# Attention band-mask operands replicated on both partition halves, so that each half's mask matmul uses its own 64 rows of the PE array

A Trainium2 kernel in raw Bass, reviewed for correctness before it was run.

## The reference

~~~python
import jax, jax.numpy as jnp
from jax import lax
import numpy as np
D_MODEL = 1024
BATCH = 1
SEQ = 1024
DEPTH = 1
DEC_BATCH = 8
DEC_SEQ = 16
PAST_LEN = 128
CHUNK = 64
WINDOW = 128
W_CHUNKS = WINDOW // CHUNK
HEAD_DIM = 64
N_HEADS = D_MODEL // HEAD_DIM
N_KV_HEADS = 4
GROUP = N_HEADS // N_KV_HEADS
Q_DIM = N_HEADS * HEAD_DIM
KV_DIM = N_KV_HEADS * HEAD_DIM
D_CONV = D_MODEL
CONV_W = 3
D_FF = ((8 * D_MODEL // 3 + 255) // 256) * 256
EPS = 1e-6
NEG_INF = -1e30
SCALE = HEAD_DIM ** -0.5
SPLITS = list(np.cumsum([D_CONV, D_CONV, D_CONV, Q_DIM, KV_DIM, KV_DIM, D_MODEL]))
IN_COLS = 3 * D_CONV + Q_DIM + 2 * KV_DIM + 2 * D_MODEL
kernel_name = "hybrid_shortconv_swa_sink_stream_step"
def rms_norm(x, w):
    xf = x.astype(jnp.float32)
    y = xf * lax.rsqrt(jnp.mean(xf * xf, axis=-1, keepdims=True) + EPS)
    return (y * w.astype(jnp.float32)).astype(x.dtype)
def mixer_inputs(x, norm_w, w_in, q_norm_w, k_norm_w):
    b, t = x.shape[:2]
    xn = rms_norm(x, norm_w)
    h, gb, gc, q, k, v, g_conv, g_attn = jnp.split(xn @ w_in, SPLITS, axis=-1)
    q = rms_norm(q.reshape(b, t, N_KV_HEADS, GROUP, HEAD_DIM), q_norm_w)
    k = rms_norm(k.reshape(b, t, N_KV_HEADS, HEAD_DIM), k_norm_w)
    v = v.reshape(b, t, N_KV_HEADS, HEAD_DIM)
    u = gc * h
    return u, gb, q, k, v, g_conv, g_attn
def causal_conv(u, prefix, w):
    t = u.shape[1]
    up = jnp.concatenate([prefix, u], axis=1)
    y = w[0] * up[:, 0:t] + w[1] * up[:, 1:t + 1] + w[2] * up[:, 2:t + 2]
    return y, up[:, -(CONV_W - 1):]
def sink_attention(q, k, v, valid, sinks):
    s = jnp.einsum('bcqhgd,bckhd->bchgqk', q, k).astype(jnp.float32) * SCALE
    s = jnp.where(valid, s, NEG_INF)
    sink = jnp.broadcast_to(sinks.astype(jnp.float32).reshape(N_KV_HEADS, GROUP)[None, None, :, :, None, None],
                            s.shape[:-1] + (1,))
    p = jax.nn.softmax(jnp.concatenate([s, sink], axis=-1), axis=-1)[..., :-1]
    return jnp.einsum('bchgqk,bckhd->bcqhgd', p.astype(v.dtype), v)
def window_attention_prompt(q, k, v, sinks):
    b, t = q.shape[:2]
    nc = t // CHUNK
    qc = q.reshape(b, nc, CHUNK, N_KV_HEADS, GROUP, HEAD_DIM)
    def band(a):
        ac = a.reshape(b, nc, CHUNK, N_KV_HEADS, HEAD_DIM)
        ap = jnp.pad(ac, ((0, 0), (W_CHUNKS, 0), (0, 0), (0, 0), (0, 0)))
        return jnp.concatenate([ap[:, j:j + nc] for j in range(W_CHUNKS + 1)], axis=2)
    kb, vb = band(k), band(v)
    chunk_idx = jnp.arange(nc)[:, None]
    src_off = jnp.repeat(jnp.arange(W_CHUNKS + 1), CHUNK)[None, :]
    valid = (chunk_idx + src_off - W_CHUNKS >= 0)[None, :, None, None, None, :]
    o = sink_attention(qc, kb, vb, valid, sinks)
    return o.reshape(b, t, Q_DIM)
def window_attention_sample(q, k, v, cache_k, cache_v, sinks):
    b, t = q.shape[:2]
    kk = jnp.concatenate([cache_k, k], axis=1)[:, None]
    vv = jnp.concatenate([cache_v, v], axis=1)[:, None]
    o = sink_attention(q[:, None], kk, vv, jnp.ones((), dtype=bool), sinks)
    return o[:, 0].reshape(b, t, Q_DIM)
def block_output(x, y_conv, y_attn, g_conv, g_attn, w_out, norm_ffn_w, w_gate, w_up, w_down):
    merged = jax.nn.sigmoid(g_conv) * y_conv + jax.nn.sigmoid(g_attn) * y_attn
    x = x + merged @ w_out
    xn = rms_norm(x, norm_ffn_w)
    return x + (jax.nn.silu(xn @ w_gate) * (xn @ w_up)) @ w_down
def setup_inputs(seed: int = 0) -> dict:
    key = jax.random.key(seed)
    ks = jax.random.split(key, 18)
    f32 = jnp.float32
    cache_len = min(WINDOW, PAST_LEN)
    nrm = lambda k, shape, s: jax.random.normal(k, shape, f32) * s
    return {
        "x_prompt": nrm(ks[0], (BATCH, SEQ, D_MODEL), 1.0),
        "x_sample": nrm(ks[1], (DEC_BATCH, DEC_SEQ, D_MODEL), 1.0),
        "state_conv": nrm(ks[2], (DEPTH, DEC_BATCH, CONV_W - 1, D_CONV), 1.0),
        "cache_k": nrm(ks[3], (DEPTH, DEC_BATCH, cache_len, N_KV_HEADS, HEAD_DIM), 1.0),
        "cache_v": nrm(ks[4], (DEPTH, DEC_BATCH, cache_len, N_KV_HEADS, HEAD_DIM), 1.0),
        "norm_mix_w": 1.0 + nrm(ks[5], (DEPTH, D_MODEL), 0.02),
        "w_in": nrm(ks[6], (DEPTH, D_MODEL, IN_COLS), D_MODEL ** -0.5),
        "conv_w": nrm(ks[7], (DEPTH, CONV_W, D_CONV), CONV_W ** -0.5),
        "q_norm_w": 1.0 + nrm(ks[8], (DEPTH, HEAD_DIM), 0.02),
        "k_norm_w": 1.0 + nrm(ks[9], (DEPTH, HEAD_DIM), 0.02),
        "sinks": nrm(ks[10], (DEPTH, N_HEADS), 0.5),
        "w_out": nrm(ks[11], (DEPTH, D_MODEL, D_MODEL), D_MODEL ** -0.5),
        "norm_ffn_w": 1.0 + nrm(ks[12], (DEPTH, D_MODEL), 0.02),
        "w_gate": nrm(ks[13], (DEPTH, D_MODEL, D_FF), D_MODEL ** -0.5),
        "w_up": nrm(ks[14], (DEPTH, D_MODEL, D_FF), D_MODEL ** -0.5),
        "w_down": nrm(ks[15], (DEPTH, D_FF, D_MODEL), D_FF ** -0.5),
    }
def reference(x_prompt, x_sample, state_conv, cache_k, cache_v, norm_mix_w, w_in, conv_w,
              q_norm_w, k_norm_w, sinks, w_out, norm_ffn_w, w_gate, w_up, w_down):
    yp, ys = x_prompt, x_sample
    conv_p, k_p, v_p, conv_s, k_s, v_s = [], [], [], [], [], []
    for l in range(DEPTH):
        u, gb, q, k, v, g_c, g_a = mixer_inputs(yp, norm_mix_w[l], w_in[l], q_norm_w[l], k_norm_w[l])
        zero_prefix = jnp.zeros((u.shape[0], CONV_W - 1, D_CONV), u.dtype)
        cy, ctail = causal_conv(u, zero_prefix, conv_w[l])
        ay = window_attention_prompt(q, k, v, sinks[l])
        yp = block_output(yp, gb * cy, ay, g_c, g_a, w_out[l], norm_ffn_w[l], w_gate[l], w_up[l], w_down[l])
        conv_p.append(ctail)
        k_p.append(k[:, -WINDOW:])
        v_p.append(v[:, -WINDOW:])
        u, gb, q, k, v, g_c, g_a = mixer_inputs(ys, norm_mix_w[l], w_in[l], q_norm_w[l], k_norm_w[l])
        cy, ctail = causal_conv(u, state_conv[l].astype(u.dtype), conv_w[l])
        ay = window_attention_sample(q, k, v, cache_k[l].astype(k.dtype), cache_v[l].astype(v.dtype), sinks[l])
        ys = block_output(ys, gb * cy, ay, g_c, g_a, w_out[l], norm_ffn_w[l], w_gate[l], w_up[l], w_down[l])
        conv_s.append(ctail)
        k_s.append(k)
        v_s.append(v)
    return (yp, ys, jnp.stack(conv_p), jnp.stack(k_p), jnp.stack(v_p),
            jnp.stack(conv_s), jnp.stack(k_s), jnp.stack(v_s))
_drawn_inputs = setup_inputs
def setup_inputs(seed=0):
    import zlib
    import numpy as np
    out = dict(_drawn_inputs(seed))
    spreads = {}
    factors = {'q_norm_w': 8.0, 'sinks': 64.0, 'norm_ffn_w': 4.287}
    for name, (base, spread) in spreads.items():
        noise = np.random.default_rng([zlib.crc32(name.encode()), seed]).standard_normal(out[name].shape)
        drawn = base * np.exp(spread * noise) if base else spread * noise
        out[name] = __import__('jax').numpy.asarray(drawn.astype(out[name].dtype))
    for name, factor in factors.items():
        out[name] = (out[name] * factor).astype(out[name].dtype)
    return out
~~~

## The kernel before

This version passed the check below.

Parts that the change does not touch are left out, as marked.

~~~python
from contextlib import ExitStack
import numpy as np
import concourse.bass as bass
from concourse import mybir
F32, F32R, BF16 = mybir.dt.float32, mybir.dt.float32r, mybir.dt.bfloat16
ALU = mybir.AluOpType
ACT = mybir.ActivationFunctionType
AX_X = mybir.AxisListType.X
P = 128
D = 1024
SEQ = 1024
DEC_B, DEC_T = 8, 16
TOK = SEQ + DEC_B * DEC_T
NT = TOK // P
NG = 3
G = TOK // NG
KT = D // P
HD = 64
NH, NKV = D // HD, 4
NV = NKV * HD
D_FF = 2816
FC = 256
NCH = D_FF // FC
EPS = 1e-6
NEG = -1e30
H_OFF, B_OFF, C_OFF, Q_OFF = 0, D, 2 * D, 3 * D
K_OFF = 4 * D
V_OFF = K_OFF + NKV * HD
GC_OFF = V_OFF + NKV * HD
GA_OFF = GC_OFF + D
UP0 = 2 + SEQ
UW = UP0 + DEC_B * (2 + DEC_T)
SLAB = KT * P
V_LATE = 4
Q_SLAB = 4
PAIR_SLAB = 12
OUT_SLAB = 52
FEAT = 2
Q_FEAT, PAIR_FEAT, OUT_FEAT = Q_SLAB - FEAT, PAIR_SLAB - FEAT, OUT_SLAB - FEAT
FFN_SLAB = 60
STEPS = 8
SLOTS = 3 * STEPS
PASSES = ((0, 0), (0, 1), (1, 0))
DU = 5
XW_TILES = 6
LEAD = 3
LAST_ROWS = [(hf, t - LEAD * hf) for t in range(NT + LEAD) for hf in range(2) if 0 <= t - LEAD * hf < NT]
LAST_POS = {ht: n for n, ht in enumerate(LAST_ROWS)}
LAST_BASE = 6 * NT
def norm_bank(ph, t, h):
    if ph == 0:
        return 5 + (2 * t + h) % 3
    return (2 * t + h) % 3 if t < 7 else (5, 6, 7, 3)[2 * (t - 7) + h]
def turn_bank(x):
    return (x + 2) % NG
class Slab:
    def __init__(self, first, per=0, i=0):
        self.n = first + per * i
        self.slot = first % 2
        self.turn = first // 2 + (per // 2) * i
def build(nc, io):
    ctx = ExitStack()
    with ctx:
        def sb(name, shape, dt=F32):
            return ctx.enter_context(nc.sbuf_tensor(name, shape, dt))
        def sem(name):
            return ctx.enter_context(nc.semaphore(name))
        def overlay(name, nbytes, *groups):
            out = []
            for group in groups:
                with ExitStack() as inner:
                    out.append([inner.enter_context(nc.sbuf_tensor(n, s, d)) for n, s, d in group])
            ctx.enter_context(nc.sbuf_tensor(name, [P, nbytes // 4], F32))
            return out
        xs = [sb("x_hi", [P, KT, TOK], F32R), sb("x_lo", [P, KT, TOK], F32R)]
        ([O], [xn_f, scratch_f, wbc_f, Gt, Ht]) = overlay(
            "o_space", KT * TOK * 4,
            [("O", [P, KT, TOK], F32)],
            [("xn_f", [P, 2, D], F32), ("scratch_f", [P, D], F32), ("wbc_f", [P, D], F32),
             ("silu_gate", [P, 2, TOK], F32), ("ffn_h", [P, 2, G], F32)])
        ([X], [V, kT, q_hi, k_hi, vst, ck, cv, ks, ksmp, vsmp, qs, mask, window, halves, ones_row]) = overlay(
            "x_space", NT * D * 4,
            [("X", [P, NT, D], F32)],
            [("V", [P, NT + 1, NKV * HD], F32), ("kT", [P, 2, P + TOK], F32),
             ("q_hi", [P, 2, 4, P], F32R), ("k_hi", [P, 2, 2 * P], F32R), ("v_stage", [P, 2, 2, P], F32),
             ("cache_k_rows", [P, 2, P], F32), ("cache_v_rows", [P, 2, P], F32), ("cache_kT", [P, 2, P], F32),
             ("sample_kT", [P, P], F32), ("sample_v", [P, P], F32), ("q_sample", [P, 2, 2, 4, DEC_T], F32),
             ("mask", [2, 3, 2 * P], BF16), ("window", [1, 2 * P - DEC_T], BF16),
             ("halves", [2, P], BF16), ("ones_row", [1, P], BF16)])
        act_bytes = 2 * 2 * TOK * 4
        ([xn_p, scratch_p, wbc_p, blockones], [Pb, PT, sqst, sqs, q_lo, k_lo], [act0]) = overlay(
            "act0_space", act_bytes,
            [("xn_p", [P, 2, D], F32), ("scratch_p", [P, D], F32), ("wbc_p", [P, D], F32), ("blockones", [P, P], F32)],
            [("probs", [P, 2, 4, 2 * P], F32), ("probsT", [P, 2, 4, P], F32), ("q_sq", [P, 4, P], F32),
             ("q_sample_sq", [P, 2, 4, DEC_T], F32),
             ("q_lo", [P, 4, P], F32R), ("k_lo", [P, 2 * P], F32R)],
            [("act0", [P, 2, 2, TOK], F32R)])
        ([A, U, S, k_full], [act1]) = overlay(
            "act1_space", act_bytes,
            [("branch", [P, 2, TOK], F32), ("u", [P, UW], F32), ("gate", [P, 2, G], F32), ("k_full", [P, 2 * P], F32)],
            [("act1", [P, 2, 2, TOK], F32R)])
        acts = [act0, act1]
        raw = [sb(f"w_raw{i}", [P, SLAB]) for i in range(2)]
        ws = [[sb(f"w_hi{i}", [P, SLAB], F32R), sb(f"w_lo{i}", [P, SLAB], F32R)] for i in range(2)]
        ident = sb("ident", [P, P])
        ones2 = sb("ones2", [P, 2])
        ones1 = sb("ones1", [P, 1])
        tails = sb("tails", [P, KT, 2 + 2 * DEC_B])
        stT = sb("stT", [P, DEC_B, 2, KT])
        cwT = sb("cwT", [P, 3, KT])
        qnw = sb("qnw", [P, 1])
        knw = sb("knw", [P, 1])
        eps = sb("eps", [P, 1])
        sinkb = sb("sinkb", [P, NH])
        sinkS = sb("sinkS", [P, 2])
        neghalf = sb("neghalf", [P, 9])
        ss = sb("ss", [P, NT])
        sd = sb("sd", [P, NT])
        rms = sb("rms", [P, NT])
        ms = sb("ms", [P, 2, 9])
        rs = sb("rs", [P, 2, 9])
        soft = sb("soft", [P, 9, 4])
        kr = A[:, 0, :].rearrange("p (r g) -> p r g", r=NG)
        kout = A[:, 1, 0:4 * P].rearrange("p (t c) -> p t c", t=2)
        rows_st, rows_cw = A[:, 1, 4 * P:5 * P], A[0:24, 1, 5 * P:6 * P]
        tout = U[0:2 + 2 * DEC_B, 0:D]
        banks = ctx.enter_context(nc.psum_tensor("banks", [P, 8, 512], F32))
        scores = banks[:, 3:5, :].rearrange("p b (h k) -> p (b h) k", k=2 * P)
        const_in = sem("const_in")
        x_in = [sem(f"x_in{t}") for t in range(NT)]
        raw_in = [sem("raw_in0"), sem("raw_in1")]
        cache_in = [sem("cache_in0"), sem("cache_in1")]
        wbc_in = sem("wbc_in")
        consts_made = sem("consts_made")
        w_hi, w_lo = sem("w_hi_ready"), sem("w_lo_ready")
        sq_done, sd_done, rms_done, xn_ready = sem("sq_done"), sem("sd_done"), sem("rms_done"), sem("xn_ready")
        xw_ready = sem("xw_ready")
        nT_done, norm_hi, norm_lo = sem("nT_done"), sem("norm_hi"), sem("norm_lo")
        gemm_ready = sem("gemm_ready")
        bank_free = [sem(f"bank_free{g}") for g in range(NG)]
        smallT, small_done = sem("smallT"), sem("small_done")
        v_ready, v_half_used, v_done = sem("v_ready"), sem("v_half_used"), sem("v_done")
        k_ms, k_sd, k_rs = sem("k_ms"), sem("k_sd"), sem("k_rs")
        kt_ready, kout_done = sem("kt_ready"), sem("kout_done")
        pads_done, masks_done = sem("pads_done"), sem("masks_done")
        qs_staged, sq_staged, k_step = sem("qs_staged"), sem("sq_staged"), sem("k_step")
        qk_staged, v_staged = sem("qk_staged"), sem("v_staged")
        s0_done, s0_used, rs_ready = sem("s0_done"), sem("s0_used"), sem("rs_ready")
        s1_done, s2_done, s3_done = sem("scores_done"), sem("probsT_done"), sem("pv_done")
        soft_done, exp_done, p_ready = sem("soft_done"), sem("exp_done"), sem("p_ready")
        pt_ready, o_done = sem("pt_ready"), sem("o_done")
# ... lines 152 to 235 left out
            def gate_up(first, per, i, c):
                for b in range(2):
                    cols(Slab(first + 2 * b, per, i), w_gate, c * FC + b * P)
                    cols(Slab(first + 2 * b + 1, per, i), w_up, c * FC + b * P)
            def down(first, per, i, c):
                for hf in range(2):
                    rows(Slab(first + hf, per, i), w_down, 2 * c, hf)
            gate_up(FFN_SLAB, 0, 0, 0)
            with sp.Fori(0, (NCH - 1) // 2) as i:
                gate_up(FFN_SLAB + 4, 12, i, 2 * i + 1)
                down(FFN_SLAB + 8, 12, i, 2 * i)
                gate_up(FFN_SLAB + 10, 12, i, 2 * i + 2)
                down(FFN_SLAB + 14, 12, i, 2 * i + 1)
            down(FFN_SLAB + 64, 0, 0, NCH - 1)
            for hf in range(2):
                for t in range(NT):
                    sp.wait_ge(d_free, NT * (8 + 2 * (NCH - 1) + hf) + t + 1)
                    dst = yp[t] if t < NT - 1 else ysm
                    sp.dma_start(dst[:, hf * 512:(hf + 1) * 512], X[:, t, hf * 512:(hf + 1) * 512]).then_inc(y_out, 16)
            sp.wait_ge(y_out, 16 * 2 * NT)
        @block.gpsimd
        def _(gp):
            gp.memset(ident[:, :], 0.0).then_inc(consts_made, 1)
            gp.wait_ge(consts_made, 1)
            gp.affine_select(out=ident[:, :], in_=ident[:, :], compare_op=ALU.not_equal, fill=1.0, base=0,
                             pattern=[[-1, P]], channel_multiplier=1).then_inc(consts_made, 1)
            gp.memset(eps[:, :], EPS).then_inc(consts_made, 1)
            gp.memset(blockones[:, :], 0.0).then_inc(consts_made, 1)
            gp.memset(ones2[:, :], 0.0).then_inc(consts_made, 1)
            gp.memset(neghalf[:, :], -0.5).then_inc(consts_made, 1)
            gp.memset(ones1[:, :], 1.0).then_inc(consts_made, 1)
            gp.wait_ge(consts_made, 7)
            for s in range(2):
                half = slice(HD * s, HD * (s + 1))
                gp.memset(blockones[half, half], 1.0).then_inc(consts_made, 1)
                gp.memset(ones2[half, s:s + 1], 1.0).then_inc(consts_made, 1)
            def split_lo(slab):
                gp.wait_ge(w_hi, slab.n + 1)
                gp.tensor_tensor(ws[slab.slot][1][:, :], raw[slab.slot][:, :], ws[slab.slot][0][:, :].bitcast(F32),
                                 ALU.subtract).then_inc(w_lo, 1)
            split_lo(Slab(0))
            split_lo(Slab(1))
            gp.dma_start(rows_st, io["state_conv"][0].rearrange("b r (j c) -> (b r j) c", c=P)).then_inc(const_in, 16)
            gp.dma_start(rows_cw, io["conv_w"][0].rearrange("w (j c) -> (w j) c", c=P)).then_inc(const_in, 16)
            for s in range(2):
                gp.dma_start(qnw[HD * s:HD * (s + 1), :], io["q_norm_w"].rearrange("a d -> d a")).then_inc(const_in, 16)
                gp.dma_start(knw[HD * s:HD * (s + 1), :], io["k_norm_w"].rearrange("a d -> d a")).then_inc(const_in, 16)
            gp.dma_start(sinkb[:, :], io["sinks"][0].partition_broadcast(P)).then_inc(const_in, 16)
            sink_rows = io["sinks"][0].rearrange("(a r) -> r a", a=2)
            for r in range(8):
                gp.dma_start(sinkS[DEC_T * r:DEC_T * (r + 1), :], sink_rows[r].partition_broadcast(DEC_T),
                             allow_slow_non_contiguous=True).then_inc(const_in, 16)
            split_lo(Slab(2))
            gp.wait_ge(norm_lo, 2 * NT)
            gp.memset(V[:, 0, :], 0.0).then_inc(pads_done, 1)
            for a in range(2):
                gp.memset(kT[:, a, 0:P], 0.0).then_inc(pads_done, 1)
            gp.memset(mask[:, :, :], 0.0).then_inc(masks_done, 1)
            gp.memset(halves[:, :], 1.0).then_inc(masks_done, 1)
            gp.memset(ones_row[:, :], 1.0).then_inc(masks_done, 1)
            gp.memset(window[:, :], NEG).then_inc(masks_done, 1)
            gp.wait_ge(masks_done, 4)
            for v in (1, 2):
                gp.affine_select(out=mask[:, v, :], in_=mask[:, v, :], compare_op=ALU.is_ge, fill=NEG, base=0,
                                 pattern=[[1, 2 * P]], channel_multiplier=-HD).then_inc(masks_done, 1)
            gp.affine_select(out=mask[:, 0, :], in_=mask[:, 0, :], compare_op=ALU.is_ge, fill=NEG, base=-P,
                             pattern=[[1, 2 * P]], channel_multiplier=0).then_inc(masks_done, 1)
            gp.affine_select(out=halves[:, :], in_=halves[:, :], compare_op=ALU.is_ge, fill=0.0, base=0,
                             pattern=[[1, P]], channel_multiplier=-HD).then_inc(masks_done, 1)
            gp.memset(window[:, P - DEC_T:P], 0.0).then_inc(masks_done, 1)
            gp.wait_ge(masks_done, 9)
            for v in range(3):
                gp.affine_select(out=mask[:, v, :], in_=mask[:, v, :], compare_op=ALU.is_ge, fill=NEG, base=3 * HD - 1,
                                 pattern=[[-1, 2 * P]], channel_multiplier=HD).then_inc(masks_done, 1)
            gp.affine_select(out=halves[:, :], in_=halves[:, :], compare_op=ALU.is_ge, fill=0.0, base=HD - 1,
                             pattern=[[-1, P]], channel_multiplier=HD).then_inc(masks_done, 1)
            split_lo(Slab(3))
            split_lo(Slab(4))
            gp.wait_ge(v_done, NT)
            gp.dma_start(io["new_v_prompt"][0, 0].rearrange("n h d -> n (h d)"), V[:, NT - 1, :]).then_inc(small_out, 16)
            gp.dma_start(io["new_v_sample"][0].rearrange("b n h d -> (b n) (h d)"), V[:, NT, :]).then_inc(small_out, 16)
            with gp.Fori(0, 2) as i:
                for j in range(4):
                    split_lo(Slab(Q_SLAB + j + 1, 4, i))
            def stage(i, t):
                par, q = t % 2, STEPS * i + t
                if t >= 1:
                    gp.wait_ge(qk_staged, q)
                    gp.wait_ge(s0_done, q)
                if t >= 2:
                    gp.wait_ge(s3_done, 3 * (q - 1))
                blocks = bass.ds(4 * i, 4)
                q_t = O[:, blocks, t * P:(t + 1) * P]
                gp.tensor_copy(q_hi[:, par, :, :], q_t)
                gp.tensor_tensor(sqst[:, :, :], q_t, q_t, ALU.mult)
                q_s = O[:, blocks, SEQ + t * DEC_T:SEQ + (t + 1) * DEC_T]
                for s in range(2):
                    own = ones2[:, s:s + 1].broadcast_to([P, 4 * DEC_T]).rearrange("p (h c) -> p h c", h=4)
                    gp.tensor_tensor(qs[:, par, s, :, :], q_s, own, ALU.mult).then_inc(qs_staged, 1)
                gp.wait_ge(qs_staged, 2 * q + 2)
                q_bd = qs[:, par, :, :, :].rearrange("p s h c -> p (s h c)")
                gp.tensor_tensor(sqs[:, :, :, :].rearrange("p s h c -> p (s h c)"), q_bd, q_bd, ALU.mult)\
                    .then_inc(sq_staged, 1)
                for dst in (k_hi[:, par, :], k_full[:, :]):
                    ins = gp.tensor_tensor(dst, kT[:, bass.ds(i, 1), t * P:(t + 2) * P].rearrange("p a k -> p (a k)"),
                                           qnw[:, :].broadcast_to([P, 2 * P]), ALU.mult)
                ins.then_inc(k_step, 1)
                if t >= 1:
                    gp.wait_ge(s1_done, 3 * (q - 1) + 2)
                gp.wait_ge(k_step, q + 1)
                gp.tensor_tensor(k_lo[:, :], k_full[:, :], k_hi[:, par, :].bitcast(F32), ALU.subtract)
                gp.tensor_tensor(q_lo[:, :, :], q_t, q_hi[:, par, :, :].bitcast(F32), ALU.subtract).then_inc(qk_staged, 1)
                gp.wait_ge(s0_used, q + 1)
                gp.tensor_tensor(rs[:, par, :], ms[:, par, :], neghalf[:, :], ALU.pow).then_inc(rs_ready, 1)
                if t == 0:
                    gp.tensor_tensor(ksmp[:, :], kT[:, bass.ds(i, 1), SEQ + P:SEQ + 2 * P].rearrange("p a k -> p (a k)"),
                                     qnw[:, :].broadcast_to([P, P]), ALU.mult)
                    gp.tensor_copy(vsmp[:, :], V[:, NT, bass.ds(i * P, P)])
                gp.tensor_copy(vst[:, par, :, :], V[:, t:t + 2, bass.ds(i * P, P)]).then_inc(v_staged, 1)
            for g in range(NG):
                gp.wait_ge(bank_free[g], Q_FEAT + 4)
            gp.wait_ge(pads_done, 3)
            gp.wait_ge(const_in, 16 * 15)
            gp.wait_ge(consts_made, 11)
            with gp.Fori(0, 2) as i:
                stage(i, 0)
                for t in range(STEPS):
                    split_lo(Slab(PAIR_SLAB + t + 1, 10, i))
                    if t + 1 < STEPS:
                        stage(i, t + 1)
                for jj in range(2):
                    split_lo(Slab(PAIR_SLAB + 9 + jj, 10, i))
            with gp.Fori(2, 4) as i:
                for c in range(10):
                    split_lo(Slab(PAIR_SLAB + c + 1, 10, i))
            gp.wait_ge(tout_done, 2)
            gp.dma_start(io["new_conv_prompt"][0, 0], tout[0:2, :]).then_inc(small_out, 16)
            gp.dma_start(io["new_conv_sample"][0].rearrange("b r c -> (b r) c"), tout[2:2 + 2 * DEC_B, :])\
# ... lines 374 to 390 left out
        def _(act):
# ... lines 392 to 434 left out
            def k_root(w):
# ... lines 436 to 438 left out
                act.activation(kr[:, w % 3, :], banks[:, 3 + w % 2, 0:G], ACT.Sqrt, bias=eps[:, :],
                               scale=1.0 / HD).then_inc(k_sd, 1)
            for w in range(6):
                g = w % 3
# ... lines 443 to 465 left out
            def out_attention(i, t, u):
# ... lines 467 to 471 left out
                else:
                    dst = O[:, bass.ds(4 * i, 4), SEQ + t * DEC_T:SEQ + (t + 1) * DEC_T]
                    src = banks[:, 7, 0:4 * DEC_T].rearrange("p (b q) -> p b q", b=4)
                act.activation(dst, src, ACT.Copy, scale=0.5).then_inc(o_done, 1)
            def exps(i, t, u):
# ... lines 477 to 480 left out
                for h in range(n):
                    c = 4 * u + 2 * (h % 2) + h // 2 if u < 2 else 8
                    scale = rs[:, par, c:c + 1]
                    act.activation(p[:, h, :], scores[:, h, :], ACT.Exp, bias=soft[:, 3, h:h + 1], scale=scale,
                                   accum_out=soft[:, 5, h:h + 1])
                act.activation(soft[:, 6, 0:n], soft[:, 4, 0:n], ACT.Exp).then_inc(exp_done, 1)
# ... lines 487 to 617 left out
        def _(dve):
# ... lines 619 to 633 left out
            def norm_lo_part(ph, t):
                for h in range(2):
                    idx = 2 * (NT * ph + t) + h
                    dve.wait_ge(norm_hi, idx + 1)
                    src = banks[:, norm_bank(ph, t, h), :].rearrange("p (k c) -> p k c", k=4)
                    where = (slice(None), slice(4 * h, 4 * h + 4), slice(t * P, (t + 1) * P))
                    dve.tensor_tensor(xs[1][where], src, xs[0][where].bitcast(F32), ALU.subtract).then_inc(norm_lo, 1)
            dve.wait_ge(wbc_in, 16)
# ... lines 642 to 661 left out
            def after_s0(i, t):
                q, par = STEPS * i + t, t % 2
                dve.wait_ge(s0_done, q + 1)
                dve.tensor_scalar(ms[:, par, :], banks[:, 7, 0:9], HD * EPS, None, ALU.add)
                dve.tensor_scalar(ks[:, par, :], banks[:, 7, P:2 * P], qnw[:, :], None, ALU.mult).then_inc(s0_used, 1)
            def out_transposed(i, t, u):
# ... lines 668 to 672 left out
            def softmax_bias(i, t, u):
# ... lines 674 to 682 left out
                dve.wait_ge(s1_done, z + 1)
                dve.tensor_reduce(soft[:, 0, 0:n], scores[:, 0:n, :], AX_X, ALU.max).then_inc(soft_done, 1)
                dve.wait_ge(rs_ready, STEPS * i + t + 1)
                dve.wait_ge(soft_done, 7 * z + 1)
# ... lines 687 to 703 left out
            def sample_view(buf, off):
                return buf[:, UP0:UW].rearrange("p (b c) -> p b c", b=DEC_B)[:, :, off:off + DEC_T]
            def sample_cols(a):
                return a[:, SEQ:TOK].rearrange("p (b c) -> p b c", b=DEC_B)
            def conv(i, jj, g):
                lo, hi = u_parts(g)
                base = 18 * i + 3 * (3 * jj + g)
                dve.wait_ge(bank_free[g], PAIR_FEAT + 10 * i + 4 * jj + 2)
                for k in range(3):
                    w = cwT[:, k, bass.ds(2 * i + jj, 1)]
                    if k:
                        dve.wait_ge(conv_step, base + k)
                    parts = [(A[:, jj, lo:hi], U[:, lo + k:hi + k])]
                    if g == 2:
# ... lines 718 to 724 left out
                if g == 2:
                    j = bass.ds(2 * i + jj, 1)
                    dve.tensor_copy(tails[:, j, 0:2].rearrange("p a r -> p (a r)"), U[:, UP0 - 2:UP0])
                    dve.tensor_copy(tails[:, j, 2:].rearrange("p a (b r) -> p (a b) r", r=2),
                                    sample_view(U, 2)[:, :, DEC_T - 2:DEC_T]).then_inc(tail_step, 1)
            def unit(i, c, g):
                f = PAIR_FEAT + 10 * i + c
# ... lines 732 to 755 left out
                elif kind == 4:
# ... lines 757 to 763 left out
                    dve.tensor_tensor(o, o, a, ALU.add).then_inc(merged, 1)
            attention_on = [True]
            def min2(i):
                return i + 1 if attention_on[0] else 2
            dve.wait_ge(small_done, 2)
            dve.memset(U[:, 0:2], 0.0).then_inc(merged, 1)
            with dve.Fori(0, 2) as i:
# ... lines 771 to 784 left out
                for jj in range(2):
                    for g in range(NG):
                        unit(i, 8 + jj, g)
            attention_on[0] = False
            def merged_lo(c):
                dve.wait_ge(m_hi, c + 1)
# ... lines 791 to 864 left out
        def _(pe):
# ... lines 866 to 899 left out
            def k_mean_square(w):
# ... lines 901 to 903 left out
                else:
                    pe.wait_ge(k_sd, w - 1)
                pe.matmul(banks[:, 3 + w % 2, 0:G], blockones[:, :], S[:, w % 2, :], start=True, stop=True)\
                    .then_inc(k_ms, 1)
            norm_transpose(0, 0)
            norm_transpose(0, 1)
            for t in range(NT):
                pe.wait_ge(norm_lo, 2 * (t + 1))
                if t >= DU:
                    pe.wait_ge(v_done, t - DU + 1)
                if t < 2:
                    pe.wait_ge(w_lo, 1)
                mm = v_unit(t, 0)
                if t < NT - V_LATE:
                    if t == 0:
                        pe.wait_ge(w_lo, 2)
                    v_unit(t, 1).then_inc(v_ready, 1)
                elif t == NT - 1:
                    mm.then_inc(v_half_used, 1)
                if t + 2 < NT:
                    norm_transpose(0, t + 2)
            for t in range(NT - V_LATE, NT):
                v_unit(t, 1).then_inc(v_ready, 1)
            for a in range(2):
                pe.wait_ge(w_lo, 3 + a)
                for g in range(NG):
                    w = 3 * a + g
                    if a == 0:
                        pe.wait_ge(v_done, NT - 3 + g)
                    feature_unit(a, a or None, g, {3: lambda: k_mean_square(w - 1)} if w else {})
            k_mean_square(5)
            with pe.Fori(0, 2) as i:
                for j in range(4):
                    pe.wait_ge(w_lo, Q_SLAB + 4 * i + j + 1)
                    for g in range(NG):
                        feature_unit(j % 2, Q_FEAT + 4 * i + j, g)
            pe.wait_ge(const_in, 16 * 15)
            pe.transpose(banks[:, 5, 0:P], rows_st, ident[:, :]).then_inc(smallT, 1)
            pe.transpose(banks[:, 5, P:P + 24], rows_cw, ident[0:24, 0:24]).then_inc(smallT, 1)
            for t in range(2):
                for a in range(2):
                    mm = pe.transpose(banks[:, 6, (2 * t + a) * P:(2 * t + a + 1) * P],
                                      kT[:, a, (NT - 1 + t) * P:(NT + t) * P], ident[:, :])
            mm.then_inc(kt_ready, 1)
            def s0(i, t):
                q, par = STEPS * i + t, t % 2
                pe.wait_ge(sq_staged, q + 1)
                pe.wait_ge(cache_in[par], 32 * (4 * i + t // 2 + 1))
                if t:
                    pe.wait_ge(o_done, SLOTS * i + 3 * (t - 1) + 1)
                for h in range(4):
                    pe.matmul(banks[:, 7, 2 * h:2 * h + 2], sqst[:, h, :], ones2[:, :], start=True, stop=True)
                pe.matmul(banks[:, 7, 8:9], sqs[:, :, :, :].rearrange("p s h c -> p (s h c)"), ones1[:, :],
                          start=True, stop=True)
                pe.transpose(banks[:, 7, P:2 * P], ck[:, par, :], ident[:, :]).then_inc(s0_done, 1)
            def s1(i, t, u):
                z, par = SLOTS * i + 3 * t + u, t % 2
                if 3 * t + u:
                    pe.wait_ge(exp_done, z)
                if u < 2:
                    pe.wait_ge(qk_staged, STEPS * i + t + 1)
                    for s in range(2):
                        if t:
                            edges = [a.rearrange("p h (c k) -> p h c k", k=HD)[:, :, 0:4:3, :]
                                     for a in (scores[:, 2 * s:2 * s + 2, :], mask[:, 1:3, :])]
                            pe.matmul(edges[0], halves[:, :], edges[1], start=True, stop=False, skip_group_check=True)
                        else:
                            for jj in range(2):
                                pe.matmul(scores[:, 2 * s + jj, :], halves[:, :], mask[:, 0, :], start=(jj == 0),
                                          stop=False, skip_group_check=True)
                    for jj in range(2):
                        b = 2 * u + jj
                        for n, (q_part, k_part) in enumerate(((q_hi[:, par, b, :], k_hi[:, par, :]),
                                                              (q_hi[:, par, b, :], k_lo[:, :]),
                                                              (q_lo[:, b, :], k_hi[:, par, :]))):
                            for s in range(2):
                                half = slice(HD * s, HD * (s + 1))
                                mm = pe.matmul(scores[:, 2 * s + jj, :], q_part[half], k_part[half],
                                               start=False, stop=(jj == 1 and n == 2), skip_group_check=True)
                else:
                    pe.wait_ge(s0_used, STEPS * i + t + 1)
                    pe.wait_ge(v_staged, STEPS * i + t + 1)
                    off = P - DEC_T - DEC_T * t
                    pe.matmul(scores[:, 0, P:2 * P], ones_row[:, :], window[:, off:off + P], start=True, stop=False,
                              skip_group_check=True)
                    for k, keys in enumerate((ks[:, par, :], ksmp[:, :])):
                        mm = pe.matmul(scores[:, 0, k * P:(k + 1) * P],
                                       qs[:, par, :, :, :].rearrange("p s h c -> p (s h c)"), keys,
                                       start=False, stop=(k == 1), skip_group_check=True)
                mm.then_inc(s1_done, 1)
            def s2(i, t, u):
                z = SLOTS * i + 3 * t + u
                pe.wait_ge(p_ready, z + 1)
                for k in range(2):
                    for h in range(4 if u < 2 else 1):
                        mm = pe.transpose(banks[:, 5 + k, h * P:(h + 1) * P], Pb[:, (3 * t + u) % 2, h, k * P:(k + 1) * P],
                                          ident[:, :])
                mm.then_inc(s2_done, 1)
            def s3(i, t, u, s0_before=None):
                z, par = SLOTS * i + 3 * t + u, t % 2
                pe.wait_ge(v_staged, STEPS * i + t + 1)
                pe.wait_ge(pt_ready, z + 1)
                if 3 * t + u:
                    pe.wait_ge(o_done, z)
                if s0_before is not None:
                    pe.wait_ge(s0_used, STEPS * i + s0_before + 1)
                if u < 2:
                    for s in range(2):
                        for k in range(2):
                            for e in range(2):
                                mm = pe.matmul(banks[HD * e:HD * (e + 1), 7, s * P:(s + 1) * P],
                                               vst[:, par, k, HD * s:HD * (s + 1)], PT[:, k, 2 * s + e, :],
                                               start=(k == 0), stop=(k == 1))
                else:
                    for e in range(2):
                        half = slice(HD * e, HD * (e + 1))
                        for s in range(2):
                            out = banks[half, 7, 2 * DEC_T * s:2 * DEC_T * (s + 1)]
                            for k, v in enumerate((cv[:, par, :], vsmp[:, :])):
                                rows = PT[:, k, 0, :].rearrange("p (s h c) -> p s h c", s=2, h=4)[:, s, e:e + 3:2, :]
                                mm = pe.matmul(out, v[:, HD * s:HD * (s + 1)], rows, start=(k == 0), stop=(k == 1))
                mm.then_inc(s3_done, 1)
            pe.wait_ge(masks_done, 13)
            with pe.Fori(0, 2) as i:
                s0(i, 0)
                for t in range(STEPS):
                    f = PAIR_FEAT + 10 * i + t
                    for u in range(3):
                        before = None if 3 * t + u == 0 else ((t, u - 1) if u else (t - 1, 2))
                        s1(i, t, u)
                        def middle():
                            if before is not None:
                                s2(i, *before)
                            if u == 2 and t + 1 < STEPS:
                                s0(i, t + 1)
                        if u == 0:
                            pe.wait_ge(w_lo, FEAT + f + 1)
                        feature_unit(t % 2, f, u, {4: middle})
                        if before is not None:
                            s0_before = t + 1 if u == 2 and t + 1 < STEPS else 0 if (t, u) == (0, 1) else None
                            s3(i, *before, s0_before)
                for jj in range(2):
                    f = PAIR_FEAT + 10 * i + 8 + jj
                    pe.wait_ge(w_lo, FEAT + f + 1)
                    for g in range(NG):
                        last = {0: lambda: s2(i, STEPS - 1, 2), 4: lambda: s3(i, STEPS - 1, 2)}
                        feature_unit(jj, f, g, last if jj == 0 and g == 0 else {})
            with pe.Fori(2, 4) as i:
                for c in range(10):
                    f = PAIR_FEAT + 10 * i + c
                    pe.wait_ge(w_lo, FEAT + f + 1)
                    for g in range(NG):
                        feature_unit(c % 2, f, g)
            pe.wait_ge(tail_step, 8)
            for h in range(2):
                pe.wait_ge(bank_free[h], OUT_FEAT)
                for k in range(4):
                    mm = pe.transpose(banks[0:2 + 2 * DEC_B, h, k * P:(k + 1) * P], tails[:, 4 * h + k, :], ident[:, :])
                mm.then_inc(tailsT, 1)
            def row_unit(bank, slot, act_slot, t):
                for k in range(2):
                    for n, (w, x) in enumerate(PASSES):
                        mm = pe.matmul(banks[:, bank, :], acts[act_slot][:, k, x, t * P:(t + 1) * P],
                                       ws[slot][w][:, k * 512:(k + 1) * 512],
                                       start=(k == 0 and n == 0), stop=(k == 1 and n == 2))
                mm.then_inc(d_ready, 1)
            def row_units(slot, s, act_slot):
                for t in range(NT):
                    if t >= DU:
                        pe.wait_ge(d_free, NT * s + t - DU + 1)
                    elif not isinstance(s, int) or s > 0:
                        pe.wait_ge(d_free, NT * (s - 1) + t + (DU if t + DU < NT else 0) + 1)
                    row_unit(3 + t % DU, slot, act_slot, t)
            for c in range(3):
                pe.wait_ge(m_lo, c + 1)
                for hf in range(2):
                    pe.wait_ge(w_lo, OUT_SLAB + 2 * c + hf + 1)
                    row_units(hf, 2 * c + hf, c % 2)
            pe.wait_ge(m_lo, 4)
            for n, (hf, t) in enumerate(LAST_ROWS):
                if n in (0, LEAD):
                    pe.wait_ge(w_lo, OUT_SLAB + 7 + (n > 0))
                pe.wait_ge(d_free, LAST_BASE + n - DU + 1 + (1 if n < DU - 1 else 0))
                row_unit(3 + n % DU, hf, 1, t)
                if hf == 1 and t >= 2:
# ... lines 1089 to 1117 left out
_INS = ["x_prompt", "x_sample", "state_conv", "cache_k", "cache_v", "norm_mix_w", "w_in", "conv_w", "q_norm_w",
        "k_norm_w", "sinks", "w_out", "norm_ffn_w", "w_gate", "w_up", "w_down"]
_OUTS = [("y_prompt", (1, SEQ, D)), ("y_sample", (DEC_B, DEC_T, D)), ("new_conv_prompt", (1, 1, 2, D)),
         ("new_k_prompt", (1, 1, P, NKV, HD)), ("new_v_prompt", (1, 1, P, NKV, HD)),
         ("new_conv_sample", (1, DEC_B, 2, D)), ("new_k_sample", (1, DEC_B, DEC_T, NKV, HD)),
         ("new_v_sample", (1, DEC_B, DEC_T, NKV, HD))]
def kernel(**inputs):
    from concourse import bacc
    from concourse.bass_utils import run_bass_kernel_spmd
    nc = bacc.Bacc("TRN2", target_bir_lowering=False, num_devices=1)
    arrays, io = {}, {}
    for name in _INS:
        a = np.ascontiguousarray(inputs[name])
        arrays[f"in_{name}"] = a
        io[name] = nc.dram_tensor(f"in_{name}", a.shape, mybir.dt.from_np(a.dtype), kind="ExternalInput").ap()
    for name, shape in _OUTS:
        io[name] = nc.dram_tensor(f"out_{name}", shape, F32, kind="ExternalOutput").ap()
# ... lines 1135 to 1138 left out
~~~

## The change

Each score bank is seeded with a mask product `halves.T @ mask` before the query-key products are added. The change widens `mask` and `halves` from 2 to 128 partitions and builds the same two useful rows at the start of each 64-partition half, with zeros in the other rows of `halves`. The mask matmul for half `s` then contracts over partitions `64s` to `64s+63`, the same rows as the query-key matmuls that accumulate into the same bank. Writes from different row tiles therefore no longer meet in one PSUM bank.

~~~diff
--- before.py
+++ after.py
@@ -84,10 +84,10 @@
             [("V", [P, NT + 1, NKV * HD], F32), ("kT", [P, 2, P + TOK], F32),
              ("q_hi", [P, 2, 4, P], F32R), ("k_hi", [P, 2, 2 * P], F32R), ("v_stage", [P, 2, 2, P], F32),
              ("cache_k_rows", [P, 2, P], F32), ("cache_v_rows", [P, 2, P], F32), ("cache_kT", [P, 2, P], F32),
              ("sample_kT", [P, P], F32), ("sample_v", [P, P], F32), ("q_sample", [P, 2, 2, 4, DEC_T], F32),
-             ("mask", [2, 3, 2 * P], BF16), ("window", [1, 2 * P - DEC_T], BF16),
-             ("halves", [2, P], BF16), ("ones_row", [1, P], BF16)])
+             ("mask", [P, 3, 2 * P], BF16), ("window", [1, 2 * P - DEC_T], BF16),
+             ("halves", [P, P], BF16), ("ones_row", [1, P], BF16)])
         act_bytes = 2 * 2 * TOK * 4
         ([xn_p, scratch_p, wbc_p, blockones], [Pb, PT, sqst, sqs, q_lo, k_lo], [act0]) = overlay(
             "act0_space", act_bytes,
             [("xn_p", [P, 2, D], F32), ("scratch_p", [P, D], F32), ("wbc_p", [P, D], F32), ("blockones", [P, P], F32)],
@@ -294,22 +294,27 @@
             gp.memset(halves[:, :], 1.0).then_inc(masks_done, 1)
             gp.memset(ones_row[:, :], 1.0).then_inc(masks_done, 1)
             gp.memset(window[:, :], NEG).then_inc(masks_done, 1)
             gp.wait_ge(masks_done, 4)
-            for v in (1, 2):
-                gp.affine_select(out=mask[:, v, :], in_=mask[:, v, :], compare_op=ALU.is_ge, fill=NEG, base=0,
-                                 pattern=[[1, 2 * P]], channel_multiplier=-HD).then_inc(masks_done, 1)
-            gp.affine_select(out=mask[:, 0, :], in_=mask[:, 0, :], compare_op=ALU.is_ge, fill=NEG, base=-P,
-                             pattern=[[1, 2 * P]], channel_multiplier=0).then_inc(masks_done, 1)
-            gp.affine_select(out=halves[:, :], in_=halves[:, :], compare_op=ALU.is_ge, fill=0.0, base=0,
-                             pattern=[[1, P]], channel_multiplier=-HD).then_inc(masks_done, 1)
+            for s in range(2):
+                own = slice(HD * s, HD * (s + 1))
+                for v in (1, 2):
+                    gp.affine_select(out=mask[own, v, :], in_=mask[own, v, :], compare_op=ALU.is_ge, fill=NEG, base=0,
+                                     pattern=[[1, 2 * P]], channel_multiplier=-HD).then_inc(masks_done, 1)
+                gp.affine_select(out=mask[own, 0, :], in_=mask[own, 0, :], compare_op=ALU.is_ge, fill=NEG, base=-P,
+                                 pattern=[[1, 2 * P]], channel_multiplier=0).then_inc(masks_done, 1)
+                gp.affine_select(out=halves[own, :], in_=halves[own, :], compare_op=ALU.is_ge, fill=0.0, base=0,
+                                 pattern=[[1, P]], channel_multiplier=-HD).then_inc(masks_done, 1)
             gp.memset(window[:, P - DEC_T:P], 0.0).then_inc(masks_done, 1)
-            gp.wait_ge(masks_done, 9)
-            for v in range(3):
-                gp.affine_select(out=mask[:, v, :], in_=mask[:, v, :], compare_op=ALU.is_ge, fill=NEG, base=3 * HD - 1,
-                                 pattern=[[-1, 2 * P]], channel_multiplier=HD).then_inc(masks_done, 1)
-            gp.affine_select(out=halves[:, :], in_=halves[:, :], compare_op=ALU.is_ge, fill=0.0, base=HD - 1,
-                             pattern=[[-1, P]], channel_multiplier=HD).then_inc(masks_done, 1)
+            gp.wait_ge(masks_done, 13)
+            for s in range(2):
+                own = slice(HD * s, HD * (s + 1))
+                for v in range(3):
+                    gp.affine_select(out=mask[own, v, :], in_=mask[own, v, :], compare_op=ALU.is_ge, fill=NEG, base=3 * HD - 1,
+                                     pattern=[[-1, 2 * P]], channel_multiplier=HD).then_inc(masks_done, 1)
+                gp.affine_select(out=halves[own, :], in_=halves[own, :], compare_op=ALU.is_ge, fill=0.0, base=HD - 1,
+                                 pattern=[[-1, P]], channel_multiplier=HD).then_inc(masks_done, 1)
+            gp.wait_ge(masks_done, 21)
             split_lo(Slab(3))
             split_lo(Slab(4))
             gp.wait_ge(v_done, NT)
             gp.dma_start(io["new_v_prompt"][0, 0].rearrange("n h d -> n (h d)"), V[:, NT - 1, :]).then_inc(small_out, 16)
@@ -962,15 +967,16 @@
                     pe.wait_ge(exp_done, z)
                 if u < 2:
                     pe.wait_ge(qk_staged, STEPS * i + t + 1)
                     for s in range(2):
+                        own = slice(HD * s, HD * (s + 1))
                         if t:
                             edges = [a.rearrange("p h (c k) -> p h c k", k=HD)[:, :, 0:4:3, :]
-                                     for a in (scores[:, 2 * s:2 * s + 2, :], mask[:, 1:3, :])]
-                            pe.matmul(edges[0], halves[:, :], edges[1], start=True, stop=False, skip_group_check=True)
+                                     for a in (scores[:, 2 * s:2 * s + 2, :], mask[own, 1:3, :])]
+                            pe.matmul(edges[0], halves[own, :], edges[1], start=True, stop=False, skip_group_check=True)
                         else:
                             for jj in range(2):
-                                pe.matmul(scores[:, 2 * s + jj, :], halves[:, :], mask[:, 0, :], start=(jj == 0),
+                                pe.matmul(scores[:, 2 * s + jj, :], halves[own, :], mask[own, 0, :], start=(jj == 0),
                                           stop=False, skip_group_check=True)
                     for jj in range(2):
                         b = 2 * u + jj
                         for n, (q_part, k_part) in enumerate(((q_hi[:, par, b, :], k_hi[:, par, :]),
@@ -1022,9 +1028,9 @@
                             for k, v in enumerate((cv[:, par, :], vsmp[:, :])):
                                 rows = PT[:, k, 0, :].rearrange("p (s h c) -> p s h c", s=2, h=4)[:, s, e:e + 3:2, :]
                                 mm = pe.matmul(out, v[:, HD * s:HD * (s + 1)], rows, start=(k == 0), stop=(k == 1))
                 mm.then_inc(s3_done, 1)
-            pe.wait_ge(masks_done, 13)
+            pe.wait_ge(masks_done, 21)
             with pe.Fori(0, 2) as i:
                 s0(i, 0)
                 for t in range(STEPS):
                     f = PAIR_FEAT + 10 * i + t
~~~

## The check

The check is the build for the chip, then a run in the instruction-level simulator with its race detector on. The run must end, and the outputs must be finite and agree with the reference within bounds. The ways it can end:

A. it passes
B. a data race: two accesses to the same memory (SBUF, PSUM or DRAM) that nothing orders, a PSUM bank conflict among them
C. a semaphore race: a wait that different increments can meet, or an increment or clear that is not ordered with a wait and can change what the wait sees
D. deadlock or hang: instructions wait on each other for ever, whether the build finds the cycle, the simulator stops, or the run times out
E. NaN or inf turns up in an output or on the way
F. wrong values: finite, but they differ from the reference by more than the check allows
G. a read of memory that was never written or still holds another tile's data, or an access out of bounds
H. the build refuses the kernel: no space, an operand or instruction that the hardware rules do not allow, or a check of the builder such as low-precision accumulation
I. the chip stops the program with an error

## The review, before the run

**Mask contents (least trust).** `affine_select` now runs on `mask[own, v, :]` and `halves[own, :]`, which for `s=1` start at partition 64. The result depends on whether the channel index counts from the operand's first partition or from partition 0. No other `affine_select` in the visible code starts off partition 0.

Counted from the operand:
- Row 0 of `halves` keeps q in 0..63, and row 1 keeps 64..127.
- For p >= 2, `q - 64p >= 0` fails for every q < 128, so the row is 0.0. The second select keeps it, because `63 - q + 64p` is positive.
- Mask row 0 keeps k in 0..191, and row 1 keeps 64..255. Variant 0 also requires k >= 128.
- Later mask rows hold 0 or -1e30, which is finite in bf16. Multiplied by zero they add only a signed zero.

The K=64 product therefore equals the old K=2 product. With an absolute index, rows 64..127 of `halves` would all be zero and bank 4 would get no mask, giving finite wrong values. Counting active channels from the instruction's start is the natural reading and the one the code assumes.

**Initialisation.** `gp.memset(mask[:, :, :], 0.0)` and the memset of `halves` now cover all 128 partitions. No row of the K=64 contraction is unwritten.

**`masks_done`.** Four memsets come first, then `wait_ge(masks_done, 4)`. The first loop adds 2 × (2+1+1) = 8 and the window memset adds 1, giving 13, which matches the wait. The second loop adds 2 × (3+1) = 8, giving 21. GpSimd and PE both wait for 21. Each wait equals every increment issued before it, so no subset can satisfy it. All of this is outside the `Fori` loops.

**Order on GpSimd.** The selects in one phase touch disjoint (half, variant) regions. The second phase rewrites the same bytes only after 13. The added wait for 21 depends only on GpSimd's own earlier work, so it cannot deadlock; it delays `split_lo(Slab(3))`.

**SBUF space.** Bytes per partition do not change with partition count: `mask` is 1536 and `halves` 256. The second x_space group sums to 36320 against 9·1024·4 = 36864, and no offset moves.

**Overlay with X.** The two tensors now physically occupy rows 2..127 inside tile 8 of `X`. `gp.wait_ge(norm_lo, 2 * NT)` orders the memsets after the input normalisation. The old tensors already overlapped full-partition accesses of `X` on partitions 0 and 1. The ordering that protected those rows, both before the memsets and after the last PE read, also protects the new ones. Some `X` writers are in omitted lines, but they have not changed.

**PE operands.** For `s=1` both operands start at partition 64 with K=64, like `q_part[half]` and `k_part[half]` in the same function. Stationary is [64,128] and moving is [64,2,2,64], or [64,256] at t=0. The output views have not changed, and each output stays in one bank.

**PSUM.** `scores[:, 2s:2s+2]` is bank 3+s. The mask matmul with `start=True` clears that bank's bits and sets only its own columns. Later `start=False` products overwrite the middle chunks once and add elsewhere, as before. At t=0 only `jj == 0` starts, so the second head's mask does not clear the first.

Row tiles improve. The Trainium skill's page "PSUM — Partial Sum Buffer" says different row tiles may not write one bank at the same time. Bank 3 now gets rows 0..63 and bank 4 rows 64..127 throughout the u < 2 path. The u = 2 path is untouched.

**Reuse of the score banks.** `pe.wait_ge(exp_done, z)` still precedes the mask matmuls, and `qk_staged` still guards the query-key operands.

**Numerics.** Unmasked positions receive exact zero, and masked ones -1e30 as before. Softmax, sink handling and scaling are unchanged.

The only suspicion that no visible line settles is the channel origin of `affine_select`, and the relative reading is much the likelier.

A 86%, B 2%, C 1%, D 1%, E 1%, F 6%, G 1%, H 2%, I 0%.

Forecast: A

## The result

The version passed the check. It also gave the right result on a Trainium2 chip.

## An earlier try

An earlier version of this change failed with a data race:

~~~text
PsumBankConflict: PSUM bank conflict (core 0): PE WRITE(banks) and the earlier PE WRITE(banks) both use PSUM bank 4, partitions 0-31, and nothing orders them: the earlier instruction is PE instruction #1030 and engine PE is only synchronized with PE instructions through #942. PSUM collision: two Tensor Engine matmuls from different row tiles (stationary operands at SBUF partitions 0 and 64, tiling mode 64x128) write the same PSUM bank quadrant (partitions 0-127 and 0-127) without ordering. The PE array runs different row tiles of one tiling mode concurrently; on trn2 this is NRT error 1004 (PSUM_COLLISION) at 4 or more fp32 columns per matmul and silently wrong sums at 1-2 columns. Order the two with a semaphore wait, or put them on different banks. (neuron-cc's scheduler fences such pairs, in a pass concourse does not run; Tile serializes the accesses to each PSUM bank.)
Prior Instruction I-6419 :  PE Matmult out=[dt.float32@banks_set+2304:[[4096, 128], [1, 256]]] in=[dt.bfloat16@mask_set:[[768, 64], [1, 256]], dt.bfloat16@halves_set:[[128, 64], [1, 128]]] start_tensor_calc=False stop_tensor_calc=False tile_size=(64, 128) tile_position=(0, 0) 
[cut]
~~~

From that version to this one:

~~~diff
--- before.py
+++ after.py
@@ -79,20 +79,20 @@
             [("xn_f", [P, 2, D], F32), ("scratch_f", [P, D], F32), ("wbc_f", [P, D], F32),
              ("silu_gate", [P, 2, TOK], F32), ("ffn_h", [P, 2, G], F32)])
         ([X], [V, kT, q_hi, k_hi, vst, ck, cv, ks, ksmp, vsmp, qs, mask, window, halves, ones_row]) = overlay(
             "x_space", NT * D * 4,
             [("X", [P, NT, D], F32)],
             [("V", [P, NT + 1, NKV * HD], F32), ("kT", [P, 2, P + TOK], F32),
              ("q_hi", [P, 2, 4, P], F32R), ("k_hi", [P, 2, 2 * P], F32R), ("v_stage", [P, 2, 2, P], F32),
              ("cache_k_rows", [P, 2, P], F32), ("cache_v_rows", [P, 2, P], F32), ("cache_kT", [P, 2, P], F32),
              ("sample_kT", [P, P], F32), ("sample_v", [P, P], F32), ("q_sample", [P, 2, 2, 4, DEC_T], F32),
-             ("mask", [HD, 3, 2 * P], BF16), ("window", [1, 2 * P - DEC_T], BF16),
-             ("halves", [HD, P], BF16), ("ones_row", [1, P], BF16)])
+             ("mask", [P, 3, 2 * P], BF16), ("window", [1, 2 * P - DEC_T], BF16),
+             ("halves", [P, P], BF16), ("ones_row", [1, P], BF16)])
         act_bytes = 2 * 2 * TOK * 4
         ([xn_p, scratch_p, wbc_p, blockones], [Pb, PT, sqst, sqs, q_lo, k_lo], [act0]) = overlay(
             "act0_space", act_bytes,
             [("xn_p", [P, 2, D], F32), ("scratch_p", [P, D], F32), ("wbc_p", [P, D], F32), ("blockones", [P, P], F32)],
             [("probs", [P, 2, 4, 2 * P], F32), ("probsT", [P, 2, 4, P], F32), ("q_sq", [P, 4, P], F32),
              ("q_sample_sq", [P, 2, 4, DEC_T], F32),
              ("q_lo", [P, 4, P], F32R), ("k_lo", [P, 2 * P], F32R)],
             [("act0", [P, 2, 2, TOK], F32R)])
         ([A, U, S, k_full], [act1]) = overlay(
@@ -289,32 +289,37 @@
             gp.wait_ge(norm_lo, 2 * NT)
             gp.memset(V[:, 0, :], 0.0).then_inc(pads_done, 1)
             for a in range(2):
                 gp.memset(kT[:, a, 0:P], 0.0).then_inc(pads_done, 1)
             gp.memset(mask[:, :, :], 0.0).then_inc(masks_done, 1)
             gp.memset(halves[:, :], 1.0).then_inc(masks_done, 1)
             gp.memset(ones_row[:, :], 1.0).then_inc(masks_done, 1)
             gp.memset(window[:, :], NEG).then_inc(masks_done, 1)
             gp.wait_ge(masks_done, 4)
-            for v in (1, 2):
-                gp.affine_select(out=mask[:, v, :], in_=mask[:, v, :], compare_op=ALU.is_ge, fill=NEG, base=0,
-                                 pattern=[[1, 2 * P]], channel_multiplier=-HD).then_inc(masks_done, 1)
-            gp.affine_select(out=mask[:, 0, :], in_=mask[:, 0, :], compare_op=ALU.is_ge, fill=NEG, base=-P,
-                             pattern=[[1, 2 * P]], channel_multiplier=0).then_inc(masks_done, 1)
-            gp.affine_select(out=halves[:, :], in_=halves[:, :], compare_op=ALU.is_ge, fill=0.0, base=0,
-                             pattern=[[1, P]], channel_multiplier=-HD).then_inc(masks_done, 1)
+            for s in range(2):
+                own = slice(HD * s, HD * (s + 1))
+                for v in (1, 2):
+                    gp.affine_select(out=mask[own, v, :], in_=mask[own, v, :], compare_op=ALU.is_ge, fill=NEG, base=0,
+                                     pattern=[[1, 2 * P]], channel_multiplier=-HD).then_inc(masks_done, 1)
+                gp.affine_select(out=mask[own, 0, :], in_=mask[own, 0, :], compare_op=ALU.is_ge, fill=NEG, base=-P,
+                                 pattern=[[1, 2 * P]], channel_multiplier=0).then_inc(masks_done, 1)
+                gp.affine_select(out=halves[own, :], in_=halves[own, :], compare_op=ALU.is_ge, fill=0.0, base=0,
+                                 pattern=[[1, P]], channel_multiplier=-HD).then_inc(masks_done, 1)
             gp.memset(window[:, P - DEC_T:P], 0.0).then_inc(masks_done, 1)
-            gp.wait_ge(masks_done, 9)
-            for v in range(3):
-                gp.affine_select(out=mask[:, v, :], in_=mask[:, v, :], compare_op=ALU.is_ge, fill=NEG, base=3 * HD - 1,
-                                 pattern=[[-1, 2 * P]], channel_multiplier=HD).then_inc(masks_done, 1)
-            gp.affine_select(out=halves[:, :], in_=halves[:, :], compare_op=ALU.is_ge, fill=0.0, base=HD - 1,
-                             pattern=[[-1, P]], channel_multiplier=HD).then_inc(masks_done, 1)
+            gp.wait_ge(masks_done, 13)
+            for s in range(2):
+                own = slice(HD * s, HD * (s + 1))
+                for v in range(3):
+                    gp.affine_select(out=mask[own, v, :], in_=mask[own, v, :], compare_op=ALU.is_ge, fill=NEG, base=3 * HD - 1,
+                                     pattern=[[-1, 2 * P]], channel_multiplier=HD).then_inc(masks_done, 1)
+                gp.affine_select(out=halves[own, :], in_=halves[own, :], compare_op=ALU.is_ge, fill=0.0, base=HD - 1,
+                                 pattern=[[-1, P]], channel_multiplier=HD).then_inc(masks_done, 1)
+            gp.wait_ge(masks_done, 21)
             split_lo(Slab(3))
             split_lo(Slab(4))
             gp.wait_ge(v_done, NT)
             gp.dma_start(io["new_v_prompt"][0, 0].rearrange("n h d -> n (h d)"), V[:, NT - 1, :]).then_inc(small_out, 16)
             gp.dma_start(io["new_v_sample"][0].rearrange("b n h d -> (b n) (h d)"), V[:, NT, :]).then_inc(small_out, 16)
             with gp.Fori(0, 2) as i:
                 for j in range(4):
                     split_lo(Slab(Q_SLAB + j + 1, 4, i))
             def stage(i, t):
@@ -957,25 +962,26 @@
                           start=True, stop=True)
                 pe.transpose(banks[:, 7, P:2 * P], ck[:, par, :], ident[:, :]).then_inc(s0_done, 1)
             def s1(i, t, u):
                 z, par = SLOTS * i + 3 * t + u, t % 2
                 if 3 * t + u:
                     pe.wait_ge(exp_done, z)
                 if u < 2:
                     pe.wait_ge(qk_staged, STEPS * i + t + 1)
                     for s in range(2):
+                        own = slice(HD * s, HD * (s + 1))
                         if t:
                             edges = [a.rearrange("p h (c k) -> p h c k", k=HD)[:, :, 0:4:3, :]
-                                     for a in (scores[:, 2 * s:2 * s + 2, :], mask[:, 1:3, :])]
-                            pe.matmul(edges[0], halves[:, :], edges[1], start=True, stop=False, skip_group_check=True)
+                                     for a in (scores[:, 2 * s:2 * s + 2, :], mask[own, 1:3, :])]
+                            pe.matmul(edges[0], halves[own, :], edges[1], start=True, stop=False, skip_group_check=True)
                         else:
                             for jj in range(2):
-                                pe.matmul(scores[:, 2 * s + jj, :], halves[:, :], mask[:, 0, :], start=(jj == 0),
+                                pe.matmul(scores[:, 2 * s + jj, :], halves[own, :], mask[own, 0, :], start=(jj == 0),
                                           stop=False, skip_group_check=True)
                     for jj in range(2):
                         b = 2 * u + jj
                         for n, (q_part, k_part) in enumerate(((q_hi[:, par, b, :], k_hi[:, par, :]),
                                                               (q_hi[:, par, b, :], k_lo[:, :]),
                                                               (q_lo[:, b, :], k_hi[:, par, :]))):
                             for s in range(2):
                                 half = slice(HD * s, HD * (s + 1))
                                 mm = pe.matmul(scores[:, 2 * s + jj, :], q_part[half], k_part[half],
@@ -1017,19 +1023,19 @@
                 else:
                     for e in range(2):
                         half = slice(HD * e, HD * (e + 1))
                         for s in range(2):
                             out = banks[half, 7, 2 * DEC_T * s:2 * DEC_T * (s + 1)]
                             for k, v in enumerate((cv[:, par, :], vsmp[:, :])):
                                 rows = PT[:, k, 0, :].rearrange("p (s h c) -> p s h c", s=2, h=4)[:, s, e:e + 3:2, :]
                                 mm = pe.matmul(out, v[:, HD * s:HD * (s + 1)], rows, start=(k == 0), stop=(k == 1))
                 mm.then_inc(s3_done, 1)
-            pe.wait_ge(masks_done, 13)
+            pe.wait_ge(masks_done, 21)
             with pe.Fori(0, 2) as i:
                 s0(i, 0)
                 for t in range(STEPS):
                     f = PAIR_FEAT + 10 * i + t
                     for u in range(3):
                         before = None if 3 * t + u == 0 else ((t, u - 1) if u else (t - 1, 2))
                         s1(i, t, u)
                         def middle():
                             if before is not None:
~~~

## Which parts matter

Each of these was run through the same check:

- the change without its part at lines 298 to 311 (from `for v in (1, 2):`) of the kernel before: deadlocked ("DeadlockException: Deadlock detected! / simulate(): machine quiescent with 17 timeline(s) still parked — deadlock: /   core 0 I-10995: parked on SemWait { wait: SyncWait { sync_type: semaphore, id: 117, ant_name: Some("w_lo_ready"), wait_mode: sem_ge_reg, wait_value: None, wait_reg: Some("SP_tmp_183") }, receive_overhead_ns: 0 }")
- the change without its part at lines 966 to 972 (from `if t:`) of the kernel before: passed the check
- the change without its part at lines 1026 to 1026 (from `pe.wait_ge(masks_done, 13)`) of the kernel before: passed the check

## Why

**Row tiles in one score bank.** For `u < 2`, half `s` writes bank `3+s` in two steps: first the mask product, then the query-key products with `q_part[half], k_part[half]`. The passing version takes the mask operands from `halves[own, :]` and `mask[own, ...]`. In bank 3 both products therefore start at partition 0, and in bank 4 both start at partition 64.

The earlier try decides this point. There `mask` was `[HD, 3, 2 * P]`, so both halves read it from partition 0 with K=64. Bank 3 was consistent. In bank 4 the mask came from row tile 0 and the query-key product from row tile 64.

The tool said "stationary operands at SBUF partitions 0 and 64, tiling mode 64x128". The prior instruction writes offset 2304 = 4·512 + 256 with a plain 256-column run. That is the `t == 0` branch with `s=1, jj=1`. The later instruction is cut off, but the `s=1` query-key matmul fits.

**Own-half matmul operands are not needed to pass this check once the rows are replicated.** The run without the part from `if t:` passed. There `halves[:, :]` and `mask[:, ...]` contract over all 128 partitions. Both copies contribute, so a masked position gets about -2e30 and an open one still gets 0, and the exponential presumably gives zero either way. The detector did not object.

The kernel before, with two-row operands at partition 0, also passed. The detector's text speaks of different row tiles "of one tiling mode", and a K=128 or two-row mask is probably in another mode. No printed line gives the mode of those matmuls.

**Replicated rows.** `halves[own, :]` for `s=1` is useful only if `affine_select` counts channels from the operand's first partition. With absolute numbers, `q - 64p` is negative for every q at p >= 64. All of `halves[64:128]` would then be zero and bank 4 would go unmasked. The passing check and the right result on the chip speak strongly for the relative count. The K=128 run does not separate the two readings, because one copy alone would mask it.

**Increment counts.** There are 4 memsets, then 2·(2+1+1) + 1 = 9, which makes 13, then 2·(3+1) = 8, which makes 21. The waits of 4, 13 and 21 match.

With the old select loops the total is 4 + 5 + 4 = 13, and that run deadlocked. PE stands at `pe.wait_ge(masks_done, 21)`, ahead of its `Fori`, so `s0(0, 0)` never runs. GpSimd, whose own wait for 21 goes out with that part, then stops in `stage(0, 0)` at `gp.wait_ge(s0_used, q + 1)`, because `s0_used` comes from the Vector engine after `s0_done`. The `split_lo` calls after that stage never happen. By the register name `SP_tmp_183`, SP is the waiter printed, parked on `w_lo_ready`, which in the printed code only `split_lo` raises. PE waits for increments that no instruction issues.

**Mask writes against PE reads.** The run with PE's wait left at 13 passed. GpSimd waits for 21 itself before any `stage` call. `stage` raises `qk_staged`, and `s1` waits on it before every mask matmul. That chain orders the selects before the reads, so PE's wait of 21 is a second guard. Removing only `gp.wait_ge(masks_done, 21)` is not run, nor is removing both guards.

**Not settled.** Old select loops with matching waits are not run. By the arithmetic above they would leave `halves[64:128]` zero, and bank 4 unmasked with finite values.

## On a chip

This version gave the right result on a Trainium2 chip, so little is left open for it. For the K=128 variant and the kernel before, no chip run is shown: the Trainium skill's page "PSUM — Partial Sum Buffer" reports collisions measured between row tiles of one tiling mode, and the vendor rule it quotes, that different row tiles may not access one bank at the same time, names no mode. This version's `u = 2` path does add a one-row product and 128-row products in bank 3, all from partition 0. Nothing shown covers, on a chip, a two-row or K=128 mask from partition 0 beside query-key operands at partition 64.

## The review in hindsight

The forecast was right. The deciding step was "Bank 3 now gets rows 0..63 and bank 4 rows 64..127 throughout the u < 2 path": the earlier try failed at that place, in bank 4, with operands at partitions 0 and 64. The count 4, 13, 21 was also right, and the run with the old loops shows what a mismatch does.

The review left the channel origin of `affine_select` open and gave it the least trust. That was a fair placement; the passing result supports the relative reading it preferred.

"Row tiles improve." follows the vendor rule on the page it names, but this check does not show the improvement. The kernel before passed with a two-row mask at partition 0 feeding bank 4, and the K=128 variant passed too. The review did not ask whether operands of 2, 64 and 128 rows share a tiling mode, which the detector's text turns on.

A smaller gap: it noted "GpSimd and PE both wait for 21" without saying which wait carries the order. The path from GpSimd's own wait through `qk_staged` to `s1` was visible, and it makes PE's wait redundant.

## What to carry to other kernels

When several matmuls accumulate into one PSUM bank, list the start partition and row count of each one's stationary operand; widening a small operand to 64 rows can put it in the same tiling mode as its neighbours and make a different start partition a collision that the detector reports. That the detector reports nothing for other row counts is no proof for the chip. When a setup loop is replicated, recount the semaphore total and every wait on it on all engines, since a wait above the total parks the kernel, and the waiter printed may be far from the line at fault. A run that passes with a wait weakened shows only that the check found no race, so find the other chain that orders the accesses before dropping the wait.
